# A change to a kernel

A Trainium2 kernel in raw Bass. Each change is traced through the code before it is run; then its result is given, and at the end why.

## The inputs

From the reference program:

~~~python
D_MODEL = 1024
BATCH = 1
SEQ = 512
DEPTH = 1
HEAD_DIM = 64
A_HEADS = 8
A_KV = 2
A_GROUP = A_HEADS // A_KV
A_WINDOW = 128
B_HEADS = 8
B_KV = 2
B_GROUP = B_HEADS // B_KV
CMP_LEN = 32
CMP_STRIDE = 16
CMP_HIDDEN = 256
SLC_LEN = 64
SLC_TOPK = 16
B_WINDOW = 512
Q_BLOCK = 128
REL_BUCKETS = 32
REL_MAX_EXACT = 16
REL_MAX_DIST = 128
PEER_HEADS = 8
PEER_KEYS = 128
PEER_EXPERTS = PEER_KEYS * PEER_KEYS
PEER_QDIM = 256
PEER_HALF = PEER_QDIM // 2
PEER_TOPK = 16
PEER_CHUNK = 128
PLE_DIM = 256
EPS = 1e-6
A_QW = A_HEADS * HEAD_DIM
A_KVW = A_KV * HEAD_DIM
B_QW = B_HEADS * HEAD_DIM
B_KVW = B_KV * HEAD_DIM
IN_SPLIT_SIZES = (A_QW, A_KVW, A_KVW, B_QW, B_KVW, B_KVW, B_KVW, B_KVW, B_KVW, B_KVW, 3 * B_HEADS, 2 * D_MODEL)
IN_COLS = sum(IN_SPLIT_SIZES)
kernel_name = "hybrid_swa_nsa_peer_block"
_drawn_inputs = setup_inputs
def setup_inputs(seed: int = 0) -> dict:
    key = jax.random.key(seed)
    ks = jax.random.split(key, 32)
    f32 = jnp.float32
    def nrm(k, shape, scale):
        return jax.random.normal(k, shape, f32) * scale
    L, D = DEPTH, D_MODEL
    return {
        'x': nrm(ks[0], (BATCH, SEQ, D), 1.0),
        'p': nrm(ks[1], (DEPTH, BATCH, SEQ, PLE_DIM), 1.0),
        'g_mix': 1.0 + nrm(ks[2], (L, D), 0.05),
        'w_in': nrm(ks[3], (L, D, IN_COLS), D ** -0.5),
        'a_sink': nrm(ks[4], (L, A_KV, A_GROUP), 0.5),
        'rel_bias': nrm(ks[5], (REL_BUCKETS, A_HEADS + B_HEADS), 0.5),
        'cmp_pos': nrm(ks[6], (L, CMP_LEN, HEAD_DIM), 0.1),
        'cmp_k_w1': nrm(ks[7], (L, CMP_LEN * HEAD_DIM, CMP_HIDDEN), (CMP_LEN * HEAD_DIM) ** -0.5),
        'cmp_k_w2': nrm(ks[8], (L, CMP_HIDDEN, HEAD_DIM), CMP_HIDDEN ** -0.5),
        'cmp_v_w1': nrm(ks[9], (L, CMP_LEN * HEAD_DIM, CMP_HIDDEN), (CMP_LEN * HEAD_DIM) ** -0.5),
        'cmp_v_w2': nrm(ks[10], (L, CMP_HIDDEN, HEAD_DIM), CMP_HIDDEN ** -0.5),
        'w_up_a': nrm(ks[11], (L, A_QW, D), A_QW ** -0.5),
        'w_up_b': nrm(ks[12], (L, B_QW, D), B_QW ** -0.5),
        'w_o': nrm(ks[13], (L, D, D), D ** -0.5),
        'g_ffn': 1.0 + nrm(ks[14], (L, D), 0.05),
        'peer_wq': nrm(ks[15], (L, D, PEER_HEADS * PEER_QDIM), D ** -0.5),
        'peer_k1': nrm(ks[16], (L, PEER_KEYS, PEER_HALF), PEER_HALF ** -0.5),
        'peer_k2': nrm(ks[17], (L, PEER_KEYS, PEER_HALF), PEER_HALF ** -0.5),
        'peer_u': nrm(ks[18], (L, PEER_EXPERTS, D), D ** -0.5),
        'peer_v': nrm(ks[19], (L, PEER_EXPERTS, D), 0.5),
        'g_ple': 1.0 + nrm(ks[20], (L, D), 0.05),
        'w_ple_gate': nrm(ks[21], (L, D, D), D ** -0.5),
        'w_ple': nrm(ks[22], (L, PLE_DIM, D), PLE_DIM ** -0.5),
        'g_final': 1.0 + nrm(ks[23], (D,), 0.05),
    }
def setup_inputs(seed=0):
    import zlib
    import numpy as np
    out = dict(_drawn_inputs(seed))
    spreads = {}
    factors = {'a_sink': 6.374, 'g_ple': 6.548}
    for name, (base, spread) in spreads.items():
        noise = np.random.default_rng([zlib.crc32(name.encode()), seed]).standard_normal(out[name].shape)
        drawn = base * np.exp(spread * noise) if base else spread * noise
        out[name] = __import__('jax').numpy.asarray(drawn.astype(out[name].dtype))
    for name, factor in factors.items():
        out[name] = (out[name] * factor).astype(out[name].dtype)
    return out
~~~

## The kernel

This version passes the check below. Parts that the changes do not touch are left out, as marked.

~~~python
import math
from contextlib import ExitStack
import numpy as np
import concourse.bass as bass
from concourse import mybir
D = 1024
S = 512
P = 128
TILES = S // P
KC = D // P
HALF = 512
DH = 64
HEADS = 8
GROUPS = 2
REP = HEADS // GROUPS
BUCKETS, MAX_EXACT, MAX_DIST = 32, 16, 128
CMP_LEN, CMP_STRIDE, CMP_HID = 32, 16, 256
NCMP = S // CMP_STRIDE - CMP_LEN // CMP_STRIDE + 1
LPAIR = CMP_LEN // 2
PK = 128
PH = 8
TK = 16
COLS = PH * TK
# ... lines 24 to 37 left out
NAT_COLS = 3 * 128 + 24
# ... lines 39 to 50 left out
RING = 5
SLOTS = 8
NG = 2
DT = (TILES - NG) * P
CHUNKS = PK
# ... lines 56 to 63 stand in the diff
    out = np.zeros((BUCKETS + 1, width), np.float32)
    for y in range(width):
        dist = y - (P - 1)
        if dist < 0:
            out[BUCKETS, y] = 1.0
# ... lines 69 to 75 left out
def build(nc, a, out):
    f32, i32, u32 = mybir.dt.float32, mybir.dt.int32, mybir.dt.uint32
    ALU, ACT, AX = mybir.AluOpType, mybir.ActivationFunctionType, mybir.AxisListType
    V, T, A, G = nc.vector, nc.tensor, nc.scalar, nc.gpsimd
    ctx = ExitStack()
    with ctx:
        def sb(name, shape, dt=f32):
            return ctx.enter_context(nc.sbuf_tensor(name, shape, dt))
        def sem(name):
            return ctx.enter_context(nc.semaphore(name))
        ident = sb("ident", [P, P])
        iota = sb("iota", [P, P])
        small = sb("small", [P, 8 + 8 + CMP_LEN + 8 + 256 + 256])
# ... lines 89 to 93 left out
        eidx = sb("eidx", [P, NG * COLS], i32)
        gate = sb("gate", [P, NG * COLS])
        stat = sb("stat", [P, 64])
        dots = sb("dots", [P, NG, COLS])
        wts = sb("wts", [P, NG, COLS])
# ... lines 99 to 104 stand in the diff
            n = int(np.prod(shape))
            assert start + n <= ARENA, (start, shape)
            v = ar[:, start:start + n]
            if dt is not None:
                v = v.bitcast(dt)
            if len(shape) == 2:
                v = v.rearrange("p (a b) -> p a b", a=shape[0])
            if len(shape) == 3:
                v = v.rearrange("p (a b c) -> p a b c", a=shape[0], b=shape[1])
            return v, start + n
        XS, ODD, SRG = 40960, 45056, 46080
        H2 = 32768
        SL = H2 + 2 * D
        xs, _ = place(XS, [TILES, D])
        ring, _ = place(ODD, [RING, D])
        odd, _ = place(ODD, [D])
        stream, end = place(SRG, [SRING, D])
        assert end == ARENA
        early, _ = place(SL, [TILES, D])
        slots = [place(SL + i * D, [D])[0] for i in range(SLOTS - 2)] + [xs[:, t, :] for t in range(NG, TILES)]
        assert SL + (SLOTS - 2) * D <= XS
        vslots = slots[:SLOTS - 2] + [place(H2 + i * D, [D])[0] for i in range(2)]
        def row_slot(n):
            return (slots if n < NG * COLS else vslots)[n % SLOTS]
        at = 0
        hT, at = place(at, [KC, S])
        oT, at = place(at, [2, REP, S])
        qk, at = place(at, [11, S])
        vn, at = place(at, [TILES, NAT_COLS])
        gsig, at = place(at, [TILES, 24])
        biasB, at = place(at, [HEADS, S])
        biasA, at = place(at, [HEADS, 2 * P])
        rbias, _ = place(at, [S + P])
        sw, at = place(at, [3, REP, S])
        pts, at = place(at, [4, S])
        gT, at = place(at, [2, 2, GROUPS * NCMP])
        kcT, at = place(at, [NCMP])
        vcs, at = place(at, [GROUPS, DH])
        cmask, at = place(at, [TILES, NCMP])
        mx, at = place(at, [32, REP])
        nm, at = place(at, [32, REP])
        den, at = place(at, [32, REP])
        rcp, at = place(at, [32, REP])
        scl, at = place(at, [32, REP])
        esk, at = place(at, [32, REP])
        cm, cme = place(at, [2, LPAIR, GROUPS * NCMP])
        gz, at = place(at, [2, KC, 2 * HT])
        assert cme <= SL and at <= XS
        mixed, _ = place(0, [CHUNKS, DT])
# ... lines 154 to 157 left out
        scr_0, _ = place(12288, [D])
        gffn, _ = place(13312, [D])
        mT, _ = place(64 * DT, [KC, S])
        s12 = [s12_0, s12_1]
        ra = 64 * DT
        for t in range(2, TILES):
            v, ra = place(ra, [2 * PH, PK])
            s12.append(v)
        assert ra == 64 * DT + KC * S
        hn = [None] * TILES
        for t in (2, 3, 0):
            hn[t], ra = place(ra, [D])
        scr = hn[0]
# ... lines 171 to 178 left out
        assert ra <= 112 * DT
        hn[1], _ = place(120 * DT, [D])
        h2T1, h2e = place(H2, [KC, HT])
        assert h2e == SL
        tops, ra = place(120 * DT - 1808, [PH, TK])
# ... lines 184 to 186 left out
        gdif, ra = place(ra, [TILES, COLS])
        gsum, ra = place(ra, [PH])
        grec, ra = place(ra, [PH])
        first, ra = place(ra, [2, COLS])
# ... lines 191 to 201 stand in the diff
        gfin, ta = place(ta, [D])
        tT, ta = place(ta, [2, KC, P])
        tsig, ta = place(ta, [2, D])
        tjunk, ta = place(ta, [D])
        assert ta <= 68 * DT
        hot, _ = place(0, [S + P])
# ... lines 208 to 216 stand in the diff
        mask_row_set = sem("mask_row_set")
        block_loaded = [sem(f"block_loaded{i}") for i in range(RING)]
        wo_block_used = sem("wo_block_used")
        pool_consts_set = sem("pool_consts_set")
# ... lines 221 to 261 left out
        experts_known = sem("experts_known")
        row_gathered = [sem(f"row_gathered{b}") for b in range(SLOTS)]
        row_used = sem("row_used")
        rows_stashed = sem("rows_stashed")
        rows_back = sem("rows_back")
        stream_loaded = [sem(f"stream_loaded{i}") for i in range(SRING)]
        split_ready = sem("split_ready")
        dense_gates_ready = sem("dense_gates_ready")
        picks_turned = sem("picks_turned")
        picks_out = sem("picks_out")
        dense_scores = sem("dense_scores")
        dense_gelu = sem("dense_gelu")
        hot1_ready = sem("hot1_ready")
        hot2_ready = sem("hot2_ready")
# ... lines 276 to 281 stand in the diff
        weights_ready = sem("weights_ready")
        dot_rows_ready = sem("dot_rows_ready")
        sum_out = sem("sum_out")
        tail_rms = sem("tail_rms")
# ... lines 286 to 296 left out
        BATCH = [(n, rh, br) for n in range(TILES) for rh in range(PAIR) for br in range(4)]
# ... lines 298 to 309 left out
        def stream_used(i):
            return (dense_scores, i + 1) if i < CHUNKS else (values_made, i - CHUNKS + 1)
        def used_up(b):
# ... lines 313 to 316 left out
            if b < B_MG:
                return proj_ready, ZT + TILES
# ... lines 319 to 331 left out
        def packed(b):
            if b < B_UP1:
                return b
            if b < B_WQ0:
                return B_UP0 + b - B_UP1
            if b < B_WO1:
                return B_UP1 + b - B_WQ0
# ... lines 339 to 348 stand in the diff
        def _(sp):
            for t in range(TILES):
                sp.dma_start(xs[:, t, :], a["x"][t * P:(t + 1) * P, :]).then_inc(x_loaded[t], 16)
            sp.dma_start(small[:, :], a["small"]).then_inc(consts_loaded, 16)
            sp.dma_start(relb[0:BUCKETS, :], a["rel_bias"]).then_inc(rel_loaded, 16)
            sp.dma_start(hot[:, :], a["hot"]).then_inc(rel_loaded, 16)
            for b in range(NBLK):
                if b >= RING:
                    sp.wait_ge(*used_up(b - RING))
                sp.dma_start(ring[:, b % RING, :], a["wpack"][packed(b), :, :]).then_inc(block_loaded[b % RING], 16)
                if b == 0:
                    sp.wait_ge(bias_rows_out, 1)
                    sp.dma_start(rdram, rbias[0:2 * HEADS, :]).then_inc(bias_rows_stored, 16)
                    sp.wait_ge(bias_rows_stored, 16)
                    for h in range(2 * HEADS):
                        w = 2 * P if h < HEADS else S
                        dst = biasA[:, h, :] if h < HEADS else biasB[:, h - HEADS, :]
                        src = bass.AP(tensor=rdram.tensor, offset=h * (S + P), ap=[[1, P], [1, w]])
                        sp.dma_start(dst, src).then_inc(bias_tiles_loaded, 16)
                if b == B_UP0:
                    sp.wait_ge(heads_out, PAIR * TILES)
# ... lines 370 to 377 stand in the diff
                else:
# ... lines 379 to 384 stand in the diff
                    sp.dma_start(wpg[:, piece, :], a["w_pg"][:, piece, :]).then_inc(consts_loaded, 16)
                if off == 0 and KC <= piece < KC + 2:
                    sp.wait_ge(values_made, 4 * piece + 4)
                    sp.dma_start(wple[:, piece - KC, :], a["w_ple"][:, piece - KC, :]).then_inc(consts_loaded, 16)
                if i == CHUNKS + TAIL_W + 40:
                    sp.wait_ge(values_made, 44)
                    sp.dma_start(pT, a["pT"]).then_inc(consts_loaded, 16)
                if i == CHUNKS + TAIL_W + 44:
                    sp.wait_ge(values_made, 48)
# ... lines 394 to 400 stand in the diff
            sp.wait_ge(out_stored, 16 * TILES)
        @block.gpsimd
        def _(pool):
            G.memset(epsc[:, :], EPS).then_inc(pool_consts_set, 1)
            G.iota(iota[:, :], pattern=[[1, P]], base=0, channel_multiplier=0,
                   allow_small_or_imprecise_dtypes=True).then_inc(pool_consts_set, 1)
            G.memset(ident[:, :], 0.0).then_inc(pool_consts_set, 1)
            G.memset(cmask, 0.0).then_inc(pool_consts_set, 1)
            pool.wait_ge(pool_consts_set, 4)
            G.affine_select(out=ident[:, :], in_=ident[:, :], compare_op=ALU.not_equal, fill=1.0, base=0,
                            pattern=[[-1, P]], channel_multiplier=1).then_inc(pool_consts_set, 1)
            G.affine_select(out=cmask, in_=cmask, compare_op=ALU.is_ge, fill=NEG, base=-(CMP_LEN - 1),
                            pattern=[[P, TILES], [-CMP_STRIDE, NCMP]], channel_multiplier=1).then_inc(pool_consts_set, 1)
            for i, (n, rh, br) in enumerate(BATCH):
                w = NCMP if br == CMP else P * len(key_tiles(n, br))
                pool.wait_ge(scale_ready, i + 1)
                for r in range(REP):
                    last = G.tensor_scalar(sw[:, i % 3, r, 0:w], sw[:, i % 3, r, 0:w],
                                           scl[:, i, r:r + 1], None, ALU.mult)
                last.then_inc(probs_ready, 1)
            def gather(n):
                values, k = divmod(n, NG * COLS)
                col = k // COLS * COLS + PICK_ORDER[k % COLS]
                if n == 0:
                    pool.wait_ge(merged, 2 * KC)
                    pool.wait_ge(experts_known, 1)
                if n == 4 * 8:
                    pool.wait_ge(experts_known, 3)
# ... lines 429 to 450 stand in the diff
            nac = [0]
            def after(ins):
                nac[0] += 1
                ins.then_inc(act_step, 1)
                act.wait_ge(act_step, nac[0])
            act.wait_ge(pool_consts_set, 1)
            def norm_rows(t, col, sq):
                after(A.activation(sq[t], xs[:, t, :], ACT.Square, accum_out=stat[:, col + t:col + t + 1]))
            for t in range(TILES):
                act.wait_ge(x_loaded[t], 16)
                norm_rows(t, 0, [early[:, i, :] for i in range(TILES)])
            A.activation(stat[:, 4:8], stat[:, 0:4], ACT.Sqrt, scale=1.0 / D, bias=epsc[:, :]).then_inc(rms_ready, 1)
            act.wait_ge(consts_loaded, 16)
            for k in range(KC):
                act.wait_ge(rows_turned, k + 1)
                A.activation(hT[:, k, :], ps[k][:, :], ACT.Copy, scale=gmix[:, k:k + 1]).then_inc(hT_ready, 1)
            for j in range(11):
                act.wait_ge(proj_ready, j + 1)
                q = j < 4 or 5 <= j < 9
                A.activation(qk[:, j, :], ps[j % 8], ACT.Copy, scale=SCALE if q else 1.0).then_inc(proj_out, 1)
            for j in range(4):
                act.wait_ge(cmp_hidden_ready, j + 1)
                A.activation(gT[:, j // 2, j % 2, :], ps[1 + j][:, 0:GROUPS * NCMP], ACT.Gelu_apprx_tanh).then_inc(cmp_gelu_ready, 1)
            for t in range(TILES):
                act.wait_ge(proj_ready, ZT + t + 1)
                A.activation(vn[:, t, :], ps[(ZT + t) % 8][:, 0:NAT_COLS], ACT.Copy).then_inc(proj_out, 1)
            act.wait_ge(proj_out, 11 + TILES)
            for t in range(TILES):
                last = A.activation(gsig[:, t, :], vn[:, t, 384:408], ACT.Sigmoid)
            last.then_inc(proj_out, 1)
            def pt_evac(i):
                n, rh, br = BATCH[i]
                rowsn = NCMP if br == CMP else P
                for q in range(PAIRS[i], PAIRS[i + 1]):
                    if q % 2 == 0:
# ... lines 486 to 488 left out
                        A.activation(pts[0:rowsn, q % 4, :], ps[5 + q % 2][0:rowsn, :], ACT.Copy).then_inc(turned_out_act, 1)
            for i in range(len(BATCH) + 2):
                if i >= 2:
                    pt_evac(i - 2)
                if i < len(BATCH):
# ... lines 494 to 496 left out
                    if br == SWA:
                        A.activation(esk[:, i, :], esk[:, i, :], ACT.Exp)
                    for r in range(REP):
                        last = A.activation(sw[:, i % 3, r, 0:w], sw[:, i % 3, r, 0:w], ACT.Exp,
                                            bias=nm[:, i, r:r + 1], accum_out=den[:, i, r:r + 1])
                    last.then_inc(exp_ready, 1)
                    if i % 2:
                        m, j = divmod(i // 2, 2)
                        act.wait_ge(gate_made, i // 2 + 1)
                        A.activation(gz[:, :, m, j * HT:(j + 1) * HT], ps[4].rearrange("p (h n) -> p h n", h=2),
                                     ACT.Copy).then_inc(gate_out, 1)
            act.wait_ge(gate_out, 2 * KC)
            for h in range(2):
                for m in range(0, KC, 2):
                    A.activation(gz[:, h, m:m + 2, :], gz[:, h, m:m + 2, :], ACT.Sigmoid).then_inc(gate_sig, 1)
            def peer_norm(t0, t1):
                for t in range(t0, t1):
                    act.wait_ge(wo_added, 2 * t + 2)
                    norm_rows(t, 8, hn)
                A.activation(stat[:, 12 + t0:12 + t1], stat[:, 8 + t0:8 + t1], ACT.Sqrt, scale=1.0 / D,
                             bias=epsc[:, :]).then_inc(rms_ready, 1)
            def turned_evac(h2T, h):
                for b in range(4):
                    act.wait_ge(rows_turned, KC + 4 * h + b + 1)
                    A.activation(h2T[:, 2 * b:2 * b + 2, :], ps[4 * h + b].rearrange("p (a b) -> p a b", a=2),
                                 ACT.Copy).then_inc(hT_ready, 1)
            def query_evac(h, p):
                act.wait_ge(query_ready, PH * h + p + 1)
                A.activation(qT[:, 2 * p:2 * p + 2, :], ps[4 + p % 2].rearrange("p (a b) -> p a b", a=2),
                             ACT.Copy).then_inc(query_out, 1)
            def score_evac(h, p):
                act.wait_ge(keyscores_ready, PH * h + p + 1)
                for t in range(2):
                    A.activation(s12[2 * h + t][:, 2 * p:2 * p + 2, :],
                                 ps[6 + p % 2][:, t * 2 * PK:(t + 1) * 2 * PK].rearrange("p (a b) -> p a b", a=2),
                                 ACT.Copy).then_inc(keyscores_out, 1)
# ... lines 533 to 538 left out
            def gate_exp(t):
                act.wait_ge(gate_args_ready, t + 1)
                A.activation(gdif[:, t, :], gdif[:, t, :], ACT.Exp).then_inc(gate_exps_ready, 1)
            def tail_norm(o):
                t = ORDER[o]
                act.wait_ge(sum_out, o + 1)
                A.activation(tjunk, xs[:, t, :], ACT.Square, accum_out=stat[:, 16 + t:17 + t]).then_inc(tail_rms, 1)
                act.wait_ge(tail_rms, 2 * o + 1)
                A.activation(stat[:, 32 + t:33 + t], stat[:, 16 + t:17 + t], ACT.Sqrt, scale=1.0 / D, bias=epsc[:, :]).then_inc(tail_rms, 1)
            def tail_gate(o):
                t = ORDER[o]
                act.wait_ge(tail_rrms, o + 1)
                for c in range(2):
                    act.wait_ge(tail_gate_made, 2 * o + c + 1)
                    A.activation(tsig[:, o % 2, c * HALF:(c + 1) * HALF], ps[TURN_BANK[o] + c], ACT.Sigmoid,
                                 scale=stat[:, 36 + t:37 + t]).then_inc(tail_gate_ready, 1)
            def tail_last_norm(o):
                t = ORDER[o]
                act.wait_ge(tail_added, o + 1)
                A.activation(tjunk, xs[:, t, :], ACT.Square, accum_out=stat[:, 20 + t:21 + t]).then_inc(final_rms, 1)
                act.wait_ge(final_rms, 2 * o + 1)
                A.activation(stat[:, 40 + t:41 + t], stat[:, 20 + t:21 + t], ACT.Sqrt, scale=1.0 / D, bias=epsc[:, :]).then_inc(final_rms, 1)
# ... lines 561 to 563 left out
            peer_norm(2, 4)
            turned_evac(h2T1, 1)
            heads_evac(1)
            gate_exp(0)
            gate_exp(1)
# ... lines 569 to 600 stand in the diff
            tail_norm(1)
            tail_gate(0)
            tail_norm(2)
            tail_last_norm(0)
# ... lines 605 to 612 left out
        def _(dve):
# ... lines 614 to 632 left out
            for t in range(TILES):
                V.tensor_scalar(early[:, t, :], xs[:, t, :], stat[:, 24 + t:25 + t], None, ALU.mult).then_inc(rows_normed, 1)
# ... lines 635 to 654 left out
            def scores(i):
# ... lines 656 to 658 left out
                if br == CMP:
                    dve.wait_ge(scores_ready, 4 * i + 4)
                    src = psum[:, 0:2, 0:2 * NCMP].rearrange("p g (r c) -> p g r c", r=2)
# ... lines 662 to 666 left out
                    V.tensor_scalar(nm[:, i, :], mx[:, i, :], NEG / 10, -1.0, ALU.max, ALU.mult).then_inc(max_ready, 1)
# ... lines 668 to 684 left out
            def row_scales(i):
# ... lines 686 to 695 left out
                V.tensor_tensor(by_group(scl[:, i, :]), by_group(rcp[:, i, :]),
                                heads_of(gsig[:, n, k * HEADS:(k + 1) * HEADS], rh), ALU.mult).then_inc(scale_ready, 1)
# ... lines 698 to 714 left out
            dve.wait_ge(proj_out, 11 + TILES + 1)
# ... lines 716 to 738 left out
            def peer_norm(t0, t1):
                dve.wait_ge(rms_ready, 2 + (t0 > 0))
                after(V.reciprocal(stat[:, 28 + t0:28 + t1], stat[:, 12 + t0:12 + t1]))
                for t in range(t0, t1):
                    V.scalar_tensor_tensor(hn[t], xs[:, t, :], stat[:, 28 + t:29 + t], gffn,
                                           ALU.mult, ALU.mult).then_inc(rows_normed, 1)
# ... lines 745 to 804 left out
            def number_experts(t, h0, h1, k0, n):
# ... lines 806 to 810 left out
                after(V.tensor_tensor(eq, eq, cidx[:, h0:h1, 0:n].unsqueeze(2).broadcast_to(shape), ALU.mult))
                after(V.tensor_reduce(esel[:, h0:h1, k0:k0 + 8], eq, AX.X, ALU.add))
            def number_low(t, half):
                number_experts(t, 4 * half, 4 * half + 4, 0, NLOW)
            def number_high(t, pair):
                number_experts(t, 2 * pair, 2 * pair + 2, 8, NCAND)
            def publish(t, h0, h1, k0, k1):
                V.tensor_copy(eidx[:, t * COLS:(t + 1) * COLS].rearrange("p (h k) -> p h k", h=PH)[:, h0:h1, k0:k1],
                              esel[:, h0:h1, k0:k1]).then_inc(experts_known, 1)
            def split(t):
                e = esel.rearrange("p h k -> p (h k)")
                i1, i2 = first[:, t - NG, :], second[:, t - NG, :]
                after(V.tensor_scalar(i1, e, 1.0 / PK, -(PK - 1) / (2 * PK), ALU.mult, ALU.add))
                after(V.tensor_scalar(i1, i1, 12582912.0, -12582912.0, ALU.add, ALU.add))
                V.scalar_tensor_tensor(i2, i1, -float(PK), e, ALU.mult, ALU.add).then_inc(split_ready, 1)
                dve.wait_ge(split_ready, t - NG + 1)
            def gates(t):
                gd = gdif[:, t, :].rearrange("p (h k) -> p h k", h=PH)
                to = gate[:, t * COLS:(t + 1) * COLS] if t < NG else gateD[:, t - NG, :]
# ... lines 830 to 832 left out
                last = V.tensor_tensor(to.rearrange("p (h k) -> p h k", h=PH), gd,
                                       grec.unsqueeze(2).broadcast_to([P, PH, TK]), ALU.mult)
                if t < NG:
# ... lines 836 to 842 left out
            def tail_turned(o):
                for c in range(2):
                    dve.wait_ge(tail_turned_pe, 2 * o + c + 1)
                    V.tensor_tensor(tT[:, o % 2, 4 * c:4 * c + 4, :], ps[TURN_BANK[o] + c].rearrange("p (a b) -> p a b", a=4),
                                    gple[:, 4 * c:4 * c + 4].unsqueeze(2).broadcast_to([P, 4, P]), ALU.mult).then_inc(tail_lhs_ready, 1)
            def tail_add(o):
                t = ORDER[o]
                dve.wait_ge(tail_embed_made, o + 1)
                for c in range(2):
                    dve.wait_ge(tail_gate_ready, 2 * o + c + 1)
                    last = V.tensor_tensor(tsig[:, o % 2, c * HALF:(c + 1) * HALF], tsig[:, o % 2, c * HALF:(c + 1) * HALF],
                                           ps[EMBED[o] + c], ALU.mult)
                after(last)
                V.tensor_tensor(xs[:, t, :], xs[:, t, :], tsig[:, o % 2, :], ALU.add).then_inc(tail_added, 1)
            def tail_out(o):
                t = ORDER[o]
                dve.wait_ge(final_rms, 2 * o + 2)
                after(V.reciprocal(stat[:, 44 + t:45 + t], stat[:, 40 + t:41 + t]))
                V.scalar_tensor_tensor(xs[:, t, :], xs[:, t, :], stat[:, 44 + t:45 + t], gfin,
# ... lines 862 to 873 stand in the diff
            for p in range(PH):
                top_of_halves(0, p)
            pair_up(0)
            top_pairs(0)
# ... lines 878 to 885 left out
                number_high(0, pair)
            publish(0, 4, 8, 0, 8)
            publish(0, 0, 8, 8, 16)
            def dot(t, k):
# ... lines 890 to 896 stand in the diff
                dve.wait_ge(gelu_ready, t + 1)
                V.tensor_tensor(wts[:, t, :], dots[:, t, :], gate[:, t * COLS:(t + 1) * COLS],
                                ALU.mult).then_inc(weights_ready, 1)
                dve.wait_ge(weights_ready, t + 1)
            def accumulate(t, k):
                n = (NG + t) * COLS + k
                w = wts[:, t, PICK_ORDER[k]:PICK_ORDER[k] + 1]
                row = row_slot(n)
                dve.wait_ge(row_gathered[n % SLOTS], 16 * (n // SLOTS + 1))
                if k == 1:
                    V.tensor_scalar(odd, row, w, None, ALU.mult).then_inc(row_used, 1)
                    return
                to = odd if k % 2 else xs[:, t, :]
                if k:
                    dve.wait_ge(row_used, n if k == 1 else n - 1)
                V.scalar_tensor_tensor(to, row, w, to, ALU.mult, ALU.add).then_inc(row_used, 1)
            def close(t):
# ... lines 914 to 923 stand in the diff
                if step == 1:
                    top_pairs(t)
                if step == 2:
                    number_low(t, 0)
# ... lines 928 to 931 left out
                if step == 4:
                    number_high(t, 2)
                    number_high(t, 3)
                    if t < NG:
# ... lines 936 to 938 left out
            def make_hots(g):
                if g >= 2:
                    dve.wait_ge(mix_made, g - 1)
                V.tensor_tensor(hot2[:, g % 2, :, :], iota[:, :].unsqueeze(1).broadcast_to([P, WGRP, P]),
                                pickT[:, 1, WGRP * g:WGRP * (g + 1)].unsqueeze(2).broadcast_to([P, WGRP, P]),
                                ALU.is_equal).then_inc(hot2_ready, 1)
# ... lines 945 to 953 stand in the diff
                    later_top(1, step)
                if off == 2 and 5 <= step < 13:
                    top_of_halves(1, step - 5)
                if off == 2 and 13 <= step < 18:
                    later_top(2, step - 13)
                if off == 2 and 18 <= step < 23:
                    later_top(3, step - 18)
# ... lines 961 to 987 stand in the diff
            close(0)
            weigh(1)
            dve.wait_ge(sum_out, 1)
            for k in range(COLS):
# ... lines 992 to 1023 left out
        def _(pe):
# ... lines 1025 to 1031 left out
            T.matmul(ps[6][0:2 * HEADS, :], relb[:, :], hot[:, 0:HALF], start=True, stop=True)
            T.matmul(ps[7][0:2 * HEADS, 0:P], relb[:, :], hot[:, HALF:S + P], start=True, stop=True).then_inc(bias_rows_ready, 1)
            pe.wait_ge(bias_rows_out, 1)
            pe.wait_ge(rows_normed, TILES)
            for k in range(KC):
                for t in range(TILES):
                    last = T.transpose(ps[k][:, t * P:(t + 1) * P], early[:, t, k * P:(k + 1) * P], ident[:, :])
                last.then_inc(rows_turned, 1)
            pe.wait_ge(hT_ready, KC)
            for j in range(ZT):
# ... lines 1042 to 1044 left out
                for k in range(KC):
                    last = T.matmul(ps[j % 8], blk(j)[:, k * P:(k + 1) * P], hT[:, k, :],
# ... lines 1047 to 1077 left out
            def queries_keys(i):
# ... lines 1079 to 1081 left out
                for rr in range(2):
# ... lines 1083 to 1086 left out
                    for g in range(GROUPS):
                        half = slice(g * DH, (g + 1) * DH)
# ... lines 1089 to 1092 left out
                        else:
                            k = qk[half, {SWA: 4, SLC: 9, WIN: 10}[br], kts[0] * P:kts[0] * P + w]
                            T.matmul(ps[2 * rr + g][:, 0:w], q, k, start=True, stop=True).then_inc(scores_ready, 1)
# ... lines 1096 to 1138 left out
            pe.wait_ge(proj_out, 11 + TILES)
# ... lines 1140 to 1181 left out
            def turn(h):
                pe.wait_ge(rows_normed, TILES + 2 * h + 2)
# ... lines 1184 to 1190 left out
            def scores(h, p):
# ... lines 1192 to 1194 left out
                for t in range(2):
                    for jj in range(2):
                        last = T.matmul(ps[6 + p % 2][:, (2 * t + jj) * PK:(2 * t + jj + 1) * PK],
                                        qT[:, 2 * p + jj, t * P:(t + 1) * P], pkeys[:, jj, :], start=True, stop=True)
                last.then_inc(keyscores_ready, 1)
            def queries(h, h2T):
# ... lines 1201 to 1203 left out
                for p in range(PH):
                    if PH * h + p >= 2:
                        pe.wait_ge(query_out, PH * h + p - 1)
                    for jj in range(2):
                        b = (B_WQ1 if h else B_WQ0) + 2 * p + jj
                        arrive(b)
                        for k in range(KC):
                            last = T.matmul(ps[4 + p % 2][:, jj * HT:(jj + 1) * HT], blk(b)[:, k * P:(k + 1) * P],
# ... lines 1212 to 1216 left out
            pe.wait_ge(heads_out, PAIR * TILES)
# ... lines 1218 to 1226 left out
            queries(1, h2T1)
            pe.wait_ge(keyscores_out, 4 * PH)
            def tail_turn(o):
# ... lines 1230 to 1233 left out
                for c in range(2):
                    for k in range(4):
                        last = T.transpose(ps[TURN_BANK[o] + c][:, k * P:(k + 1) * P],
                                           xs[:, t, (4 * c + k) * P:(4 * c + k + 1) * P], ident[:, :])
                    last.then_inc(tail_turned_pe, 1)
            def tail_gate(o):
                pe.wait_ge(consts_loaded, 16 * 14)
                pe.wait_ge(tail_lhs_ready, 2 * o + 2)
                for c in range(2):
                    for k in range(KC):
                        last = T.matmul(ps[TURN_BANK[o] + c], tT[:, o % 2, k, :], wpg[:, k, c * HALF:(c + 1) * HALF],
                                        start=(k == 0), stop=(k == KC - 1))
                    last.then_inc(tail_gate_made, 1)
            def tail_embed(o):
                t = ORDER[o]
                if o == 0:
                    pe.wait_ge(row_used, NG * COLS)
# ... lines 1251 to 1254 left out
                for c in range(2):
                    for k in range(2):
                        last = T.matmul(ps[EMBED[o] + c], pT[:, k, t * P:(t + 1) * P], wple[:, k, c * HALF:(c + 1) * HALF],
                                        start=(k == 0), stop=(k == 1))
                last.then_inc(tail_embed_made, 1)
            def next_block(i):
                pe.wait_ge(stream_loaded[i % SRING], 16 * (i // SRING + 1))
                return stream[:, i % SRING, :]
            def turn_picks():
# ... lines 1264 to 1276 stand in the diff
                u = next_block(c)
# ... lines 1278 to 1300 stand in the diff
            for c in range(CHUNKS - SRING):
                next_block(CHUNKS + c)
                values(c, 0)
                values(c, 1).then_inc(values_made, 1)
            for c in range(CHUNKS - SRING, CHUNKS):
                next_block(CHUNKS + c)
# ... lines 1307 to 1309 left out
            for c in range(CHUNKS - SRING, CHUNKS):
                values(c, 1).then_inc(values_made, 1)
            for t in range(TILES):
                tail_gate(t)
                tail_embed(t)
                if t + 1 < TILES:
                    tail_turn(t + 1)
OUT_SHAPE = (1, S, D)
def lay_out(i):
# ... lines 1319 to 1333 left out
    for w in ("cmp_k_w1", "cmp_v_w1"):
        w1 = f[w][0].reshape(LPAIR, P, CMP_HID)
        blocks += [w1[4 * b:4 * b + 4].transpose(1, 0, 2).reshape(P, D) for b in range(4)]
    blocks += [wn[:, 2 * b:2 * b + 2].reshape(P, D) for b in range(NATB)]
    for m in range(KC):
        blocks += [by_chunk(w_in, run(m_g + m * P)), by_chunk(w_in, run(m_g + D + m * P))]
    up = np.concatenate([f["w_up_a"][0], f["w_up_b"][0]])
    up = up.reshape(2, GROUPS, REP, DH, D).transpose(0, 2, 1, 3, 4).reshape(2 * HEADS * DH, D)
# ... lines 1342 to 1344 left out
    assert len(blocks) == NPACK
    pos = f["cmp_pos"][0].T
    w2 = np.stack([f["cmp_k_w2"][0].reshape(2, P, DH), f["cmp_v_w2"][0].reshape(2, P, DH)])
    small = np.concatenate([
        f["g_mix"][0].reshape(KC, P).T, f["g_ple"][0].reshape(KC, P).T, np.concatenate([pos, pos]),
        np.broadcast_to(f["a_sink"][0].reshape(1, HEADS), (P, HEADS)),
        w2.transpose(2, 0, 1, 3).reshape(P, -1),
        f["peer_k1"][0].T, f["peer_k2"][0].T], axis=1)
    rel = f["rel_bias"]
    return {
# ... lines 1355 to 1359 left out
        "g_ffn": np.broadcast_to(f["g_ffn"][0][None], (P, D)),
        "g_final": np.broadcast_to(f["g_final"][None], (P, D)),
        "pT": f["p"][0, 0].T.reshape(2, P, S).transpose(1, 0, 2),
        "w_ple": f["w_ple"][0].reshape(2, P, D).transpose(1, 0, 2),
        "w_pg": f["w_ple_gate"][0].reshape(KC, P, D).transpose(1, 0, 2),
# ... lines 1365 to 1382 left out
~~~

## The check

Each version is built for the chip and then run in the instruction-level simulator with its race detector on. The run must end, and the outputs must be finite and agree with the reference within bounds. A version can fail by a data race, a semaphore race, a deadlock, NaN or inf, wrong values, a read of memory that it has not written, or a refusal by the build. The simulator fills memory that was never written with NaN and refuses most reads of bytes that still belong to an earlier tile.

## Change 1, to the kernel above

~~~diff
--- before.py
+++ after.py
@@ -56,8 +56,11 @@
 SRING = 4
 WGRP = 4
 WG = DT // WGRP
-W_AT = 96
-W_STEP = 2
+FIRST_MIX = 62
+TURN_AT = 59
+EARLY_DOTS = 112
+STEP_DOTS = 2
+LATE = 4
 HT = 2 * P
 def bucket_onehot():
     width = S + P
@@ -99,6 +102,7 @@
         relb = sb("relb", [BUCKETS + 1, 2 * HEADS])
         epsc = sb("epsc", [P, 1])
         candno = sb("candno", [P, NCAND])
+        late_gelu = sb("late_gelu", [P, LATE, DT])
         ARENA = 50176
         ar = sb("arena", [P, ARENA])
         def place(start, shape, dt=None):
@@ -191,11 +195,10 @@
         second, ra = place(ra, [2, COLS])
         gateD, ra = place(ra, [2, COLS])
         assert ra == 120 * DT
-        TURN_AT = 112
         pickT, _ = place(ODD, [3, DT])
-        hot1, ha = place(H2, [2, WGRP, P])
+        hot1, ha = place(XS, [2, WGRP, P])
         hot2, ha = place(ha, [2, WGRP, P])
-        assert ha == SL
+        assert ha == XS + NG * D
         wpg, ta = place(0, [KC, D])
         wple, ta = place(ta, [2, D])
         pT, ta = place(ta, [2, S])
@@ -208,9 +211,17 @@
         hot = hot[0:BUCKETS + 1, :]
         psum = ctx.enter_context(nc.psum_tensor("psum", [P, 8, HALF], f32))
         ps = [psum[:, i, :] for i in range(8)]
-        hp2 = psum[:, 0:2, :].rearrange("p a b -> p (a b)")
+        dot_rows = [psum[:, 2 * t:2 * t + 2, :].rearrange("p a b -> p (a b)") for t in range(NG)]
+        def chunk_scores(c):
+            return ps[6 + c % 2][:, 0:DT]
+        def mix_bank(g):
+            return ps[4 + g % 2]
+        def groups_before(c):
+            return min(max(c - FIRST_MIX, 0), WG)
+        def first_copied(g):
+            return FIRST_MIX + g + 1
         rdram = nc.dram_tensor("bias_rows", (2 * HEADS, S + P), f32, kind="Internal").ap()
-        xdram = nc.dram_tensor("late_rows", (TILES - NG, P, D), f32, kind="Internal").ap()
+        xdram = nc.dram_tensor("late_rows", (TILES, P, D), f32, kind="Internal").ap()
         x_loaded = [sem(f"x_loaded{t}") for t in range(TILES)]
         consts_loaded = sem("consts_loaded")
         rel_loaded = sem("rel_loaded")
@@ -276,6 +287,8 @@
         hot2_gated = sem("hot2_gated")
         mix_made = sem("mix_made")
         mix_applied = sem("mix_applied")
+        mix_copied = sem("mix_copied")
+        late_applied = sem("late_applied")
         values_made = sem("values_made")
         first_tile_made = sem("first_tile_made")
         gelu_ready = sem("gelu_ready")
@@ -339,10 +352,10 @@
             if b < B_WQ1:
                 return B_WO0 + b - B_WO1
             return B_UP1 + b - B_WQ1
-        BANK = 2
+        VALUE_BANK = (6, 4)
         TAIL_W = 44
         ORDER = (0, 2, 3, 1)
-        TURN_BANK = (6, 2, 6, 2)
+        TURN_BANK = (2, 6, 2, 6)
         EMBED = (0, 4, 0, 4)
         block = ctx.enter_context(nc.Block())
         @block.sync
@@ -370,8 +383,8 @@
                     sp.dma_start(gffn, a["g_ffn"]).then_inc(consts_loaded, 16)
                 if b == B_WQ1 + RING - 1:
                     sp.wait_ge(wo_added, 2 * TILES)
-                    for t in range(NG, TILES):
-                        sp.dma_start(xdram[t - NG, :, :], xs[:, t, :]).then_inc(rows_stashed, 16)
+                    for t in range(TILES):
+                        sp.dma_start(xdram[t, :, :], xs[:, t, :]).then_inc(rows_stashed, 16)
             for i in range(2 * CHUNKS):
                 if i < SRING:
                     sp.wait_ge(*used_up(NBLK - 1 - (NBLK - 2 - i) % RING))
@@ -379,6 +392,10 @@
                     sp.wait_ge(*stream_used(i - SRING))
                 src = a["ut"][i, :, :] if i < CHUNKS else a["vd"][i - CHUNKS, :, :]
                 sp.dma_start(stream[:, i % SRING, :], src).then_inc(stream_loaded[i % SRING], 16)
+                if i == CHUNKS + SRING - 1:
+                    sp.wait_ge(mix_made, WG)
+                    for t in range(NG):
+                        sp.dma_start(xs[:, t, :], xdram[t, :, :]).then_inc(rows_back, 16)
                 piece, off = divmod(i - CHUNKS - TAIL_W, 4)
                 if off == 0 and 0 <= piece < KC:
                     sp.wait_ge(values_made, 4 * piece + 4)
@@ -394,7 +411,7 @@
                     sp.dma_start(gfin, a["g_final"]).then_inc(consts_loaded, 16)
             sp.wait_ge(row_used, NG * COLS)
             for t in range(NG, TILES):
-                sp.dma_start(xs[:, t, :], xdram[t - NG, :, :]).then_inc(rows_back, 16)
+                sp.dma_start(xs[:, t, :], xdram[t, :, :]).then_inc(rows_back, 16)
             for o, t in enumerate(ORDER):
                 sp.wait_ge(tile_done, o + 1)
                 sp.dma_start(out[t * P:(t + 1) * P, :], xs[:, t, :]).then_inc(out_stored, 16)
@@ -429,22 +446,16 @@
                 if n == COLS:
                     pool.wait_ge(experts_known, 4)
                 if n == SLOTS - 2:
-                    pool.wait_ge(rows_stashed, 16 * (TILES - NG))
+                    pool.wait_ge(rows_stashed, 16 * TILES)
                     pool.wait_ge(rows_normed, 2 * TILES)
                 if n >= SLOTS:
                     pool.wait_ge(row_used, n - SLOTS + 1)
                 if values and k < SLOTS and n % SLOTS >= SLOTS - 2:
-                    pool.wait_ge(mix_made, WG)
+                    pool.wait_ge(dense_scores, CHUNKS)
                 G.indirect_dma_start(out=row_slot(n), out_offset=None, in_=a["v"] if values else a["u"],
                                      in_offset=bass.IndirectOffsetOnAxis(ap=eidx[:, col:col + 1], axis=0)
                                      ).then_inc(row_gathered[n % SLOTS], 16)
-            before = COLS + W_AT + SLOTS
-            for n in range(before):
-                gather(n)
-            for g in range(WG):
-                if g % W_STEP == W_STEP - 1 and g // W_STEP >= 1:
-                    gather(before + g // W_STEP - 1)
-            for n in range(before + WG // W_STEP - 1, 2 * NG * COLS):
+            for n in range(2 * NG * COLS):
                 gather(n)
         @block.scalar
         def _(act):
@@ -569,32 +580,49 @@
             def gelu_dots(t):
                 act.wait_ge(row_used, COLS * (t + 1))
                 A.activation(dots[:, t, :], dots[:, t, :], ACT.Gelu_apprx_tanh).then_inc(gelu_ready, 1)
-            for c in range(CHUNKS):
-                if c == 8:
-                    act.wait_ge(experts_known, 3)
-                if c == 64:
-                    act.wait_ge(split_ready, 2)
-                if c == 120:
-                    act.wait_ge(dot_rows_ready, 2)
+            def dense_activate(c):
+                late = WGRP * groups_before(c)
+                sc = chunk_scores(c)
                 act.wait_ge(dense_scores, c + 1)
-                A.activation(mixed[:, c, :], ps[6 + c % 2][:, 0:DT], ACT.Gelu_apprx_tanh).then_inc(dense_gelu, 1)
-                if c == 40:
-                    gate_exp(2)
-                if c == 56:
-                    gate_exp(3)
-                if c == 104:
-                    gelu_dots(0)
-                if c == TURN_AT:
-                    act.wait_ge(picks_turned, 2)
-                    A.activation(pickT[:, 0:2, :], ps[2].rearrange("p (a b) -> p a b", a=2), ACT.Copy).then_inc(picks_out, 1)
-                    A.activation(pickT[:, 2, :], ps[3][:, 0:DT], ACT.Copy).then_inc(picks_out, 1)
-            act.wait_ge(picks_out, 2)
-            for g in range(WG):
+                if late:
+                    if c - LATE > FIRST_MIX:
+                        act.wait_ge(late_applied, c - LATE - FIRST_MIX)
+                    last = A.activation(late_gelu[:, c % LATE, 0:late], sc[:, 0:late], ACT.Gelu_apprx_tanh)
+                if late < DT:
+                    last = A.activation(mixed[:, c, late:DT], sc[:, late:DT], ACT.Gelu_apprx_tanh)
+                last.then_inc(dense_gelu, 1)
+            def copy_mix(g):
+                c0 = first_copied(g)
+                act.wait_ge(mix_made, g + 1)
+                A.activation(mixed[:, c0:CHUNKS, WGRP * g:WGRP * (g + 1)],
+                             mix_bank(g).rearrange("p (j c) -> p c j", j=WGRP)[:, c0:CHUNKS, :],
+                             ACT.Copy).then_inc(mix_copied, 1)
+            def gate_hots(g):
                 act.wait_ge(hot2_ready, g + 1)
                 for j in range(WGRP):
                     last = A.activation(hot2[:, g % 2, j, :], hot2[:, g % 2, j, :], ACT.Copy,
                                         scale=pickT[:, 2, WGRP * g + j:WGRP * g + j + 1])
                 last.then_inc(hot2_gated, 1)
+            for c in range(CHUNKS):
+                if c == 8:
+                    act.wait_ge(experts_known, 3)
+                if c == TURN_AT:
+                    act.wait_ge(picks_turned, 2)
+                    A.activation(pickT[:, 0:2, :], ps[4].rearrange("p (a b) -> p a b", a=2), ACT.Copy).then_inc(picks_out, 1)
+                    A.activation(pickT[:, 2, :], ps[5][:, 0:DT], ACT.Copy).then_inc(picks_out, 1)
+                    act.wait_ge(picks_out, 2)
+                g = c - FIRST_MIX
+                if 1 <= g <= WG:
+                    copy_mix(g - 1)
+                dense_activate(c)
+                if 0 <= g + 1 < WG:
+                    gate_hots(g + 1)
+                if c == 40:
+                    gate_exp(2)
+                if c == 48:
+                    gate_exp(3)
+                if c == 104:
+                    gelu_dots(0)
             gelu_dots(1)
             act.wait_ge(values_made, 72)
             tail_norm(0)
@@ -862,12 +890,12 @@
                                        ALU.mult, ALU.mult).then_inc(tile_done, 1)
             def add_dense(t):
                 if t == NG:
-                    dve.wait_ge(rows_back, 16 * (TILES - NG))
+                    dve.wait_ge(rows_back, 16 * TILES)
                     dve.wait_ge(first_tile_made, 1)
                 else:
                     dve.wait_ge(values_made, CHUNKS)
                 for c in range(2):
-                    b = BANK + 2 * (t - NG) + c
+                    b = VALUE_BANK[t - NG] + c
                     last = V.tensor_tensor(xs[:, t, c * HALF:(c + 1) * HALF], xs[:, t, c * HALF:(c + 1) * HALF], ps[b],
                                            ALU.add)
                 last.then_inc(sum_out, 1)
@@ -890,7 +918,7 @@
                 n = t * COLS + k
                 col = PICK_ORDER[k]
                 dve.wait_ge(row_gathered[n % SLOTS], 16 * (n // SLOTS + 1))
-                V.tensor_tensor_reduce(out=row_slot(n), in0=hp2, in1=row_slot(n),
+                V.tensor_tensor_reduce(out=row_slot(n), in0=dot_rows[t], in1=row_slot(n),
                                        scale=1.0, scalar=0.0, op0=ALU.mult, op1=ALU.add,
                                        accum_out=dots[:, t, col:col + 1]).then_inc(row_used, 1)
             def weigh(t):
@@ -914,10 +942,20 @@
                 dve.wait_ge(row_used, (NG + t + 1) * COLS)
                 V.tensor_tensor(xs[:, t, :], xs[:, t, :], odd, ALU.add).then_inc(sum_out, 1)
             def apply_mix(g):
-                dve.wait_ge(mix_made, g + 1)
-                at = mixed[:, :, WGRP * g:WGRP * (g + 1)]
-                V.tensor_tensor(at, at, ps[4 + g % 4].rearrange("p (j c) -> p c j", j=WGRP),
+                c0 = first_copied(g)
+                dve.wait_ge(mix_copied, g + 1)
+                dve.wait_ge(dense_gelu, c0)
+                at = mixed[:, 0:c0, WGRP * g:WGRP * (g + 1)]
+                V.tensor_tensor(at, at, mix_bank(g).rearrange("p (j c) -> p c j", j=WGRP)[:, 0:c0, :],
                                 ALU.mult).then_inc(mix_applied, 1)
+            def apply_late(c):
+                late = WGRP * groups_before(c)
+                if late == 0:
+                    return
+                dve.wait_ge(dense_gelu, c + 1)
+                dve.wait_ge(mix_copied, groups_before(c))
+                V.tensor_tensor(mixed[:, c, 0:late], mixed[:, c, 0:late], late_gelu[:, c % LATE, 0:late],
+                                ALU.mult).then_inc(late_applied, 1)
             def later_top(t, step):
                 if step == 0:
                     pair_up(t)
@@ -945,9 +983,13 @@
                 V.tensor_tensor(hot1[:, g % 2, :, :], iota[:, :].unsqueeze(1).broadcast_to([P, WGRP, P]),
                                 pickT[:, 0, WGRP * g:WGRP * (g + 1)].unsqueeze(2).broadcast_to([P, WGRP, P]),
                                 ALU.is_equal).then_inc(hot1_ready, 1)
-            V.tensor_copy(hp2, hn[0]).then_inc(dot_rows_ready, 1)
-            dve.wait_ge(dot_rows_ready, 1)
-            for k in range(COLS):
+            for t in range(NG):
+                V.tensor_copy(dot_rows[t], hn[t]).then_inc(dot_rows_ready, 1)
+            dve.wait_ge(dot_rows_ready, NG)
+            def dots_until(n0, n1):
+                for n in range(n0, n1):
+                    dot(*divmod(n, COLS))
+            for k in range(EARLY_DOTS):
                 dot(0, k)
                 step, off = divmod(k, 4)
                 if off == 2 and step < 5:
@@ -961,27 +1003,26 @@
                 if k == 40:
                     gates(0)
                     gates(1)
-                if k == 96:
+                if k == 100:
                     gates(2)
-            dve.wait_ge(row_used, COLS)
-            V.tensor_copy(hp2, hn[1]).then_inc(dot_rows_ready, 1)
-            dve.wait_ge(dot_rows_ready, 2)
-            for k in range(W_AT):
-                dot(1, k)
-                if k == 10:
                     gates(3)
             dve.wait_ge(picks_out, 2)
-            dve.wait_ge(dense_scores, CHUNKS)
-            for g in range(WG):
-                make_hots(g)
-                if g >= 2:
-                    apply_mix(g - 2)
-                if g % W_STEP == W_STEP - 1:
-                    dot(1, W_AT + g // W_STEP)
-            apply_mix(WG - 2)
-            apply_mix(WG - 1)
-            for k in range(W_AT + WG // W_STEP, COLS):
-                dot(1, k)
+            dve.wait_ge(rows_stashed, 16 * TILES)
+            make_hots(0)
+            done = EARLY_DOTS
+            for s in range(WG + 1):
+                if s + 1 < WG:
+                    make_hots(s + 1)
+                if s >= 1:
+                    apply_late(FIRST_MIX + s - 1)
+                    apply_mix(s - 1)
+                more = min(done + STEP_DOTS, NG * COLS)
+                dots_until(done, more)
+                done = more
+            for c in range(FIRST_MIX + WG, CHUNKS):
+                apply_late(c)
+            dots_until(done, NG * COLS)
+            dve.wait_ge(rows_back, 16 * NG)
             weigh(0)
             for k in range(COLS):
                 accumulate(0, k)
@@ -1264,13 +1305,24 @@
                 pe.wait_ge(split_ready, 2)
                 pe.wait_ge(dense_gates_ready, 2)
                 for t in range(2):
-                    T.transpose(ps[2][:, t * P:(t + 1) * P], first[:, t, :], ident[:, :])
+                    T.transpose(ps[4][:, t * P:(t + 1) * P], first[:, t, :], ident[:, :])
                 for t in range(2):
-                    last = T.transpose(ps[2][:, DT + t * P:DT + (t + 1) * P], second[:, t, :], ident[:, :])
+                    last = T.transpose(ps[4][:, DT + t * P:DT + (t + 1) * P], second[:, t, :], ident[:, :])
                 last.then_inc(picks_turned, 1)
                 for t in range(2):
-                    last = T.transpose(ps[3][:, t * P:(t + 1) * P], gateD[:, t, :], ident[:, :])
+                    last = T.transpose(ps[5][:, t * P:(t + 1) * P], gateD[:, t, :], ident[:, :])
                 last.then_inc(picks_turned, 1)
+            def mix(g):
+                pe.wait_ge(hot1_ready, g + 1)
+                pe.wait_ge(hot2_gated, g + 1)
+                if g < 2:
+                    pe.wait_ge(picks_out, 2)
+                else:
+                    pe.wait_ge(mix_applied, g - 1)
+                for j in range(WGRP):
+                    last = T.matmul(mix_bank(g)[:, j * P:(j + 1) * P], hot1[:, g % 2, j, :], hot2[:, g % 2, j, :],
+                                    start=True, stop=True)
+                last.then_inc(mix_made, 1)
             for c in range(CHUNKS):
                 if c == TURN_AT:
                     turn_picks()
@@ -1278,23 +1330,16 @@
                 if c >= 2:
                     pe.wait_ge(dense_gelu, c - 1)
                 for k in range(KC):
-                    last = T.matmul(ps[6 + c % 2][:, 0:DT], u[:, k * P:(k + 1) * P], h2T1[:, k, :], start=(k == 0), stop=(k == KC - 1))
+                    last = T.matmul(chunk_scores(c), u[:, k * P:(k + 1) * P], h2T1[:, k, :], start=(k == 0), stop=(k == KC - 1))
                 last.then_inc(dense_scores, 1)
+                if 0 <= c - FIRST_MIX < WG:
+                    mix(c - FIRST_MIX)
             pe.wait_ge(dense_gelu, CHUNKS)
-            pe.wait_ge(picks_out, 2)
-            for g in range(WG):
-                pe.wait_ge(hot1_ready, g + 1)
-                pe.wait_ge(hot2_gated, g + 1)
-                if g >= 4:
-                    pe.wait_ge(mix_applied, g - 3)
-                for j in range(WGRP):
-                    last = T.matmul(ps[4 + g % 4][:, j * P:(j + 1) * P], hot1[:, g % 2, j, :], hot2[:, g % 2, j, :],
-                                    start=True, stop=True)
-                last.then_inc(mix_made, 1)
             pe.wait_ge(mix_applied, WG)
+            pe.wait_ge(late_applied, CHUNKS - 1 - FIRST_MIX)
             def values(c, t):
                 for h in range(2):
-                    last = T.matmul(ps[BANK + 2 * t + h], mixed[:, c, t * P:(t + 1) * P],
+                    last = T.matmul(ps[VALUE_BANK[t] + h], mixed[:, c, t * P:(t + 1) * P],
                                     stream[:, c % SRING, h * HALF:(h + 1) * HALF],
                                     start=(c == 0), stop=(c == CHUNKS - 1))
                 return last
~~~

### Trace

**Step 1. The diff in order.**
1. Constants: `FIRST_MIX = 62`, `TURN_AT = 59`, `EARLY_DOTS = 112`, `STEP_DOTS = 2`, `LATE = 4`; the `W_*` pair goes.
2. New SBUF tensor `late_gelu` `[P, 4, 256]`.
3. `hot1`, `hot2` move from `H2` to `XS`, over `xs[0]` and `xs[1]`.
4. `dot_rows` takes PSUM banks 0-3, chunk scores 6/7, mixes 4/5; `xdram` holds four tiles.
5. New semaphores `mix_copied`, `late_applied`.
6. `VALUE_BANK = (6, 4)`; `TURN_BANK` is swapped.
7. SP stashes four tiles, and restores tiles 0, 1 after `mix_made` 64 and tiles 2, 3 at the end, all on `rows_back`.
8. Pool gathers run in one plain loop; the `H2` slots wait on `dense_scores`.
9. ACT mixes inside the chunk loop; the `split_ready` and `dot_rows_ready` waits go.
10. DVE: `add_dense` waits 64, `apply_mix` is split, `apply_late` is new, the dots are rescheduled, and `dve.wait_ge(rows_back, 16 * NG)` is new.
11. PE: picks go to banks 4/5, `mix` runs inside the chunk loop.

**Step 2. SBUF bytes.** Arena 200704, `ident` and `iota` 1024, `small` 568*4 = 2272, `eidx` and `gate` 2048, `stat` 256, `dots` and `wts` 2048, `relb` 64, `epsc` 4. That is 208420. `candno` is NCAND words, and NCAND is not printed; 50 would give 200. Adding 4096 gives about 212716, against about 208 KiB. Lines 89 to 93 are left out. On the printed lines the total fits, narrowly.

**Step 3. Early writes over scratch.** At c = 63 `copy_mix(0)` writes `mixed[63:128, 0:4]`, which covers `hn[0]` (88*DT), `hn[1]` (120*DT), `gdif`, `first`, `second` and `gateD`. Are all of these dead? ACT at c = 59 waits `picks_turned` 2. PE reaches that after `split_ready` 2 and `dense_gates_ready` 2, and after its transposes read `first`, `second`, `gateD`. Both `dot_rows` copies precede the splits on DVE and are closed by `dve.wait_ge(dot_rows_ready, NG)`. The removed waits at c = 64 and c = 120 are thereby covered. The copy also waits `mix_made` 1, hence `hot1_ready`, issued after `gates(3)` at k = 100. This overlap is ordered.

**Step 4. Mix pipeline by hand.** WG = 64.
- `gate_hots(0)` runs at ACT c = 61 and `gate_hots(1)` at c = 62. PE runs `mix(0)` after chunk 62.
- ACT c = 63 waits `mix_made` 1, copies, activates `late = 4`, then needs `hot2_ready` 3. DVE at s = 1 runs `make_hots(2)` after `mix_made` 1, then `apply_mix(0)` with `mix_copied` 1 and `dense_gelu` 63.
- Middle, c = 100: 38 groups, late 152. ACT waits `late_applied` 34, which is `apply_late(96)`, the previous tenant of slot 0.
- Last: `mix(63)` after chunk 125, `copy_mix(63)` at c = 126, `c0` = 126. DVE s = 64 runs `apply_late(125)` and `apply_mix(63)`. The totals are 64 mixes and 65 late products, matching `CHUNKS - 1 - FIRST_MIX`.

No cycle appears. Each group's columns are either multiplied for chunks below `c0` or copied for chunks from `c0`, so the arithmetic covers every element once.

**Step 5. PSUM banks.** The Trainium skill's PSUM page makes any two engines on one bank and quadrant at once a collision. Banks 4/5: picks are read before `picks_out` 2, and `mix(0)`, `mix(1)` wait for it. ACT's copy precedes DVE's product by `mix_copied`, and `mix(g)` waits `mix_applied` g-1. Values take 6/7 after `dense_gelu` 128 and 4/5 after `mix_applied` 64. `apply_mix` and `dot` each have one PSUM tensor input, which is legal on DVE. Tail turns now start in bank 2, last read by dots of tile 1; `tail_turn`'s wait is left out, so that order cannot be read from the print.

**Step 6. Dots and gathers.** DVE does 112 dots, then 2 on each of 65 trips, reaching 242; the final call does 14, ending at 256. `gelu_dots(0)` at ACT c = 104 needs `row_used` 128, met at s = 7. `gate_exp(3)` at c = 48 precedes `gates(3)`. Rows 262 and 263 land in `H2` after `dense_scores` 128, the last read of `h2T1`. No stall or overlap here.

**Step 7. Restoring tiles 0 and 1.** `make_hots(0)` overwrites `xs[0]` after `rows_stashed` 64. SP issues the restores after `mix_made` 64, when PE has read every hot tile, and that chain includes DVE's stash wait, so `xdram` is written. SP reaches i = 131 once `dense_scores` is 128, and mixes precede that on PE. Memory order holds up to the restore's completion.

**Step 8. Who can meet the wait at 32?** The first pair of DMAs adds 32 and `dve.wait_ge(rows_back, 16 * NG)` consumes it. The second pair adds 32 more:
`sp.wait_ge(row_used, NG * COLS)` then `sp.dma_start(xs[:, t, :], xdram[t, :, :]).then_inc(rows_back, 16)`.
Does anything hold the second pair until DVE has passed its wait, or until the first pair has landed? `row_used` 256 comes from the last dot, before DVE's wait. The SP loop's last wait is `values_made` 124 at i = 255; PE reaches that after `mix_applied` 64 and `late_applied` 65, also before DVE's wait. SP itself never waits on `rows_back`. So both are open.

The Trainium skill's DMA page says that completion is not FIFO per issuing engine, and that two DMAs in flight sharing a semaphore can let a wait pass before the earlier one has landed. Count 32 can be tile 0's 16 plus tile 2's 16, with tile 1 outstanding.

The final wait of 64 in `add_dense` is a full total and is sound. Compare `stream_loaded`, per slot, and `row_gathered`, whose reuse waits on `row_used`: there the next increment follows the consumer. `rows_back` lacks that edge.

**Step 9. Timing against order.** In ordinary timing, 124 value chunks take far longer than the last 14 dots, so DVE likely passes on the right increments and the values come out right. That is no semaphore edge. A detector that follows ordering sees an intermediate wait with unordered later increments.

**Step 10. Weighing.** The mix schedule, banks and overlays close. The tight space sum and the hidden tail wait remain small risks. The open item is `rows_back` at 32, which different DMA increments can meet; values would probably survive, so the forecast is a semaphore race report, with passing possible if the detector only judges the timing that occurred.

Verdict before the run: it fails with a semaphore race (chance of passing: 37 in 100).

### Result

The version passed the check. It also gave the right result on a Trainium2 chip.

## Why change 1 passed

A near version failed with a data race:

~~~text
PsumBankConflict: PSUM bank conflict (core 0): Activation READ(psum) and the earlier PE WRITE(psum) both use PSUM bank 6, partitions 0-31, and nothing orders them: the earlier instruction is PE instruction #1430 and engine Activation is only synchronized with PE instructions through #1420.
Prior Instruction I-9846 :  PE Matmult out=[dt.float32@psum_set+3328:[[4096, 128], [1, 256]]] in=[dt.float32@arena_set+33024:[[50176, 128], [1, 256]], dt.float32@arena_set+48256:[[50176, 128], [1, 128]]] start_tensor_calc=False stop_tensor_calc=False tile_size=(128, 128) tile_position=(0, 0) 
[cut]
~~~

From that version to this one (the hunks that bear on the fault; 5 others are left out):

~~~diff
--- before.py
+++ after.py
@@ -212,6 +214,5 @@
         dot_rows = [psum[:, 2 * t:2 * t + 2, :].rearrange("p a b -> p (a b)") for t in range(NG)]
         def chunk_scores(c):
-            half = c // 2 % 2
-            return ps[6 + c % 2][:, half * DT:(half + 1) * DT]
+            return ps[6 + c % 2][:, 0:DT]
         def mix_bank(g):
             return ps[4 + g % 2]
@@ -585,5 +586,7 @@
                 act.wait_ge(dense_scores, c + 1)
                 if late:
-                    last = A.activation(sc[:, 0:late], sc[:, 0:late], ACT.Gelu_apprx_tanh)
+                    if c - LATE > FIRST_MIX:
+                        act.wait_ge(late_applied, c - LATE - FIRST_MIX)
+                    last = A.activation(late_gelu[:, c % LATE, 0:late], sc[:, 0:late], ACT.Gelu_apprx_tanh)
                 if late < DT:
                     last = A.activation(mixed[:, c, late:DT], sc[:, late:DT], ACT.Gelu_apprx_tanh)
@@ -952,5 +955,5 @@
                 dve.wait_ge(dense_gelu, c + 1)
                 dve.wait_ge(mix_copied, groups_before(c))
-                V.tensor_tensor(mixed[:, c, 0:late], mixed[:, c, 0:late], chunk_scores(c)[:, 0:late],
+                V.tensor_tensor(mixed[:, c, 0:late], mixed[:, c, 0:late], late_gelu[:, c % LATE, 0:late],
                                 ALU.mult).then_inc(late_applied, 1)
             def later_top(t, step):
@@ -1326,8 +1328,6 @@
                     turn_picks()
                 u = next_block(c)
-                if c >= 4:
-                    pe.wait_ge(dense_gelu, c - 3)
-                if c - 4 > FIRST_MIX:
-                    pe.wait_ge(late_applied, c - 4 - FIRST_MIX)
+                if c >= 2:
+                    pe.wait_ge(dense_gelu, c - 1)
                 for k in range(KC):
                     last = T.matmul(chunk_scores(c), u[:, k * P:(k + 1) * P], h2T1[:, k, :], start=(k == 0), stop=(k == KC - 1))
~~~

The place most likely to break is PSUM banks 6 and 7, where PE writes chunk scores while ACT reads earlier ones. `return ps[6 + c % 2][:, 0:DT]` gives each chunk a bank that chunk c-2 used. `pe.wait_ge(dense_gelu, c - 1)` holds PE until ACT has finished chunk c-2: its `last.then_inc(dense_gelu, 1)` sits on the later of its two reads.

The near version put two chunks into one bank, `half * DT`, and for ACT's reads waited at most `pe.wait_ge(dense_gelu, c - 3)`. PE could then write chunk c into one half of a bank while ACT still read chunk c-2 in the other half. The message fits: the PE output `psum_set+3328` is bank 6 (3072) plus 256, the second half. The ACT read's half is not printed; likely the first.

The deciding rule is the Trainium skill's PSUM page: engines must be kept apart by bank and quadrant, not by address. The message applies the same bank rule.

`late_gelu` makes the shorter pipeline workable: DVE multiplies from SBUF, so bank reuse needs only ACT's completion. Its slots are guarded by `act.wait_ge(late_applied, c - LATE - FIRST_MIX)`.

The trace in hindsight. Steps 8 and 10 went wrong as a forecast. Step 8 is right that no printed edge holds the second `rows_back` pair behind `dve.wait_ge(rows_back, 16 * NG)`, and the passing version still has this. But its "So both are open" is wrong about the first pair's landing, and its example of tile 2's 16 arriving with tile 1 outstanding falls with it. `values_made` 124 needs stream blocks that SP issued behind the first pair, and by the DMA page an engine's semaphore increment lands only after that engine's earlier writes. With these 128-partition DMAs spread over the same 16 engines, the first pair has landed before the second is issued. What was assumed without checking is that the second pair could fill the count of 32 before the first pair has landed. Step 9 had itself worked out that the 124 value chunks before the second pair take far longer than the last 14 dots, and that the values would likely come out right. That timing reading is no order; that the first pair has landed before the second is issued is one. The simulator and chip passes show no harm in those runs, and a run with the second pair early was not run.

Step 5 cleared banks 4/5 and the hand-over of 6/7 to the values, but never checked chunk against chunk in 6/7, where the near version failed. `chunk_scores(c)` beside `pe.wait_ge(dense_gelu, c - 1)` would have closed it. The recounts of 65 late products, 242 dots and 34 agree with the code.

To carry over. When PE is allowed to run further ahead of the engine reading its PSUM output, check that the wait covers the last reader of the whole bank, since disjoint halves of one bank still collide.
